# A change to a kernel

A Trainium2 kernel in Tile. Each change is traced through the code before it is run; then its result is given, and at the end why.

## The inputs

From the reference program:

~~~python
D_MODEL = 1024
BATCH = 1
SEQ = 256
DEPTH = 2
HEAD_DIM = 64
GDN_WIDTH = 3 * D_MODEL // 8
CONV_WIDTH = D_MODEL // 4
FOX_WIDTH = D_MODEL - GDN_WIDTH - CONV_WIDTH
MIX_WIDTH = GDN_WIDTH + CONV_WIDTH + FOX_WIDTH
GDN_HEADS = GDN_WIDTH // HEAD_DIM
FOX_HEADS = FOX_WIDTH // HEAD_DIM
GDN_SHORT_CONV = 4
GDN_CHUNK = 64
CONV_KERNEL = 31
FOX_BLOCK = 128
FFN_DENSE = ((8 * D_MODEL // 3 + 127) // 128) * 128
N_EXPERTS = 8
TOP_K = 2
FFN_EXPERT = 7 * D_MODEL // 2
MOE_BLOCK = 128
N_DENSE = (DEPTH + 1) // 2
N_MOE = DEPTH // 2
DEEPNORM_ALPHA = (2 * DEPTH) ** 0.25
DEEPNORM_BETA = (8 * DEPTH) ** -0.25
LN_EPS = 1e-5
NORM_EPS = 1e-6
IN_SIZES = (GDN_WIDTH, GDN_WIDTH, GDN_WIDTH, GDN_HEADS, GDN_HEADS, GDN_WIDTH,
            2 * CONV_WIDTH,
            FOX_WIDTH, FOX_WIDTH, FOX_WIDTH, FOX_HEADS)
IN_COLS = sum(IN_SIZES)
CHUNK = 64
WINDOW = 128
WIN_CHUNKS = WINDOW // CHUNK
BAND = (WIN_CHUNKS + 1) * CHUNK
ATTN_WIDTH = D_MODEL // 2
LRU_WIDTH = D_MODEL
def setup_inputs(seed=0):
    out = dict(first_inputs(seed))
    for name, value in second_inputs(seed + 1).items():
        if name != "x":
            out[name + "_2"] = value
    return out
def setup_inputs(seed=0):
    import zlib
    import numpy as np
    out = dict(_drawn_inputs(seed))
    spreads = {}
    factors = {'gdn_norm_w': 3.478,
     'cnv_dw_b': 3.565,
     'cnv_ln_g': 3.551,
     'cnv_ln_b': 7.442,
     'gate_bias_2': 3.543,
     'attn_sinks_2': 23.894,
     'lru_ba_2': 8.0,
     'lru_bx_2': 4.388,
     'mem_norm_2': 8.0,
     'conv_b_2': 2.873,
     'ffn2_norm_2': 4.315}
    for name, (base, spread) in spreads.items():
        noise = np.random.default_rng([zlib.crc32(name.encode()), seed]).standard_normal(out[name].shape)
        drawn = base * np.exp(spread * noise) if base else spread * noise
        out[name] = jnp.asarray(drawn.astype(out[name].dtype))
    for name, factor in factors.items():
        out[name] = (out[name] * factor).astype(out[name].dtype)
    return out
~~~

## The kernel

This version passes the check below. Parts that the changes do not touch are left out, as marked.

~~~python
import math
from itertools import chain
from contextlib import ExitStack
import numpy as np
import concourse.bass as bass
import concourse.tile as tile
from concourse import mybir
F32 = mybir.dt.float32
F32R = mybir.dt.float32r
BF16 = mybir.dt.bfloat16
I32 = mybir.dt.int32
AF = mybir.ActivationFunctionType
# ... lines 13 to 16 left out
D = 1024
# ... lines 18 to 23 left out
CH = 2048
# ... lines 25 to 29 left out
    same = (j // 64) == (c // 64)
# ... lines 31 to 80 left out
def _params(inp):
    cols, rows = {}, {}
    g = lambda n: np.asarray(inp[n])
    for l in range(2):
# ... lines 85 to 90 left out
        for n in ("cnv_dw_b", "cnv_ln_g", "cnv_ln_b", "ln_mix_g", "ln_mix_b", "ln_ffn_g", "ln_ffn_b"):
# ... lines 92 to 111 left out
_SHAPES = {
    'mix_scale': (2, 1024), 'gdn_conv_w': (2, 4, 1152), 'gdn_a_log': (2, 6), 'gdn_dt_bias': (2, 6),
    'gdn_norm_w': (2, 64), 'cnv_dw_w': (2, 31, 256), 'cnv_dw_b': (2, 256), 'cnv_ln_g': (2, 256),
    'cnv_ln_b': (2, 256), 'fox_f_bias': (2, 6), 'ln_mix_g': (2, 1024), 'ln_mix_b': (2, 1024),
    'ln_ffn_g': (2, 1024), 'ln_ffn_b': (2, 1024), 'ffn1_norm_2': (2, 1024), 'mix_norm_2': (2, 1024),
    'gate_bias_2': (2, 3072), 'attn_sinks_2': (2, 8), 'conv_w_2': (2, 4, 1024), 'conv_b_2': (2, 1024),
    'lru_ba_2': (2, 1024), 'lru_bx_2': (2, 1024), 'lru_lambda_2': (2, 1024), 'mem_norm_2': (2, 1024),
    'ffn2_norm_2': (2, 1024), 'final_norm_2': (1024,),
}
_z = {k: np.zeros(s, np.float32) for k, s in _SHAPES.items()}
_c, _r = _params(_z)
P_OFF, _pa = _pack(_c, 1)
R_OFF, _ra = _pack(_r, 0)
P_N, R_N = _pa.shape[1], _ra.shape[0]
SMALL = {
    'x': (128, KD, T), 'mem': (128, KD, T), 'cst': C_ARR.shape, 'pc': (128, P_N), 'pr': (1, R_N),
    'wrt': (128, KD, NE), 'lru': (2, 2, 128, 8, 64),
}
STREAM = {
    's1': 2 * D * 3218 + 2 * D * D + 3 * D * FF,
    'sm': NE * 3 * D * FE,
    's2': 2 * (D * 6400 + 512 * D + D * D + 512 * D + D * D + D * D + 6 * D * FF),
}
RAW = 4
NG2 = 12
CS = 1024
FIRST = 768
NHL = 4
LATE = 1
MORE = 2
AHEAD = 2
FREE = 1
PRE = 4
FILL = dict(s='c'*4,g='c'*7)
WHOLE = 'wwwwwpppwww'
# ... lines 147 to 153 stand in the diff
QPERM = [0, 4, 1, 5, 2, 6, 3, 7]
class K:
    def __init__(self, tc, nc, a, ctx):
        self.tc, self.nc, self.a, self.ctx = tc, nc, a, ctx
        self.log = {s: [] for s in STREAM}
        self.pos = {s: 0 for s in STREAM}
        self.cur = None
        ep = lambda **kw: ctx.enter_context(tc.tile_pool(**kw))
        self.base = ep(name="base", bufs=1)
        self.wp = ep(name="wp", bufs=1)
        dram = ep(name="dram", bufs=1, space=bass.MemoryType.DRAM)
        self.kv = [dram.tile([128, KD, T], F32, name=f"kv{l}") for l in range(2)]
        self.kvdone, self.later = [[], []], []
        self.pm = ep(name="pm", bufs=1, space=PSUM)
        self.ph = None
        self.spare = ()
        self.more, self.nraw, self.apart, self.early = 0, 0, False, []
        self.lazy, self.nlazy, self.pin, self.free = None, 0, False, 0
    def act(self, out, in_, func, bias=0.0, scale=1.0, **kw):
        if func == AF.Copy:
            return self.nc.scalar.activation(out, in_, func, scale=scale, **kw)
        return self.nc.scalar.activation(out, in_, func, bias=bias, scale=scale, **kw)
    def tt(self, out, a, b, op):
        return self.nc.vector.tensor_tensor(out=out, in0=a, in1=b, op=op)
    def ts(self, out, a, s1, op0, s2=None, op1=None):
        if op1 is None:
            return self.nc.vector.tensor_scalar(out=out, in0=a, scalar1=s1, scalar2=None, op0=op0)
        return self.nc.vector.tensor_scalar(out=out, in0=a, scalar1=s1, scalar2=s2, op0=op0, op1=op1)
    def stt(self, out, a, s, b, op0, op1):
        return self.nc.vector.scalar_tensor_tensor(out=out, in0=a, scalar=s, in1=b, op0=op0, op1=op1)
    def mm(self, out, l, r, start, stop, **kw):
        return self.nc.tensor.matmul(out, lhsT=l, rhs=r, start=start, stop=stop, skip_group_check=True, **kw)
    def mm3(self, out, lp, rp, start, stop):
        (lh, ll), (rh, rl) = lp, rp
        self.mm(out, lh, rh, start, False)
# ... lines 189 to 272 left out
    def run_pieces(self, st, pieces, pre=None, whole=False):
        i = 0
        while i < len(pieces):
            n, j = 0, i
            while j < len(pieces) and n + pieces[j][4] <= (FIRST if pre and not i else CH):
# ... lines 278 to 284 left out
                raw = pre
            o = 0
            while whole and i < j:
                w = pieces[i][4]
                yield pieces[i], raw[:, o:o + w]
                o += w
                i += 1
            while i < j:
                w, m = 0, i
                while m < j and w + pieces[m][4] <= CS:
                    w += pieces[m][4]
                    m += 1
                hi = self.wp.tile([128, CS], F32R, name="hi", tag="hi", bufs=NHL)
                lo = self.wp.tile([128, CS], F32R, name="lo", tag="lo", bufs=NHL)
                two = (self.act(hi[:, :w], raw[:, o:o + w], AF.Copy),
                       self.tt(lo[:, :w], raw[:, o:o + w], hi[:, :w].bitcast(F32), ALU.subtract))
                self.free -= 1
                if self.pin and self.free < 0:
                    for inst in two:
                        self.tc.keep_in_program_order(inst)
                o += w
                w = 0
                for q in pieces[i:m]:
                    yield q, (hi[:, w:w + q[4]], lo[:, w:w + q[4]])
                    w += q[4]
                i = m
    def preload(self, st, pieces, m):
        i = 0
        for _ in range(m):
            n, j = 0, i
            while j < len(pieces) and n + pieces[j][4] <= CH:
                n += pieces[j][4]
                j += 1
            self.early.append((pieces[i:j], self.load_chunk(st, pieces[i:j], n)))
            i = j
    def raw(self):
# ... lines 321 to 332 stand in the diff
        off = self.pos[st]
        self.pos[st] += 128 * n
        self.log[st].append((tuple(pieces), off, n))
        raw = self.raw()
        src = self.a[st][off:off + 128 * n].rearrange("(p n) -> p n", p=128)
        self.nc.sync.dma_start(out=raw[:, :n], in_=src)
        return raw
    def bank(self, tag="mm", shape=(2, 256), dt=F32):
        return self.pm.tile([128] + list(shape), dt, name="ps_" + tag, tag=tag, bufs=PSB[tag])
    def sb(self, shape, name, dt=F32, bufs=1):
        return self.ph.tile([128] + list(shape), dt, name=name, tag=name, bufs=bufs)
    def projS(self, *args, **kw):
        for _ in self.projG(*args, **kw):
            pass
    def projG(self, st, groups, K_, rhs, evict, korder=None, hook=None, pre=None, pin=False, whole=None):
        order = korder or list(range(K_))
        pieces = self.pieces(groups, order)
        it = self.run_pieces(st, pieces, pre, whole is not None)
        i0, m = 0, 0
        self.pin, self.free = self.lazy is not None, FREE
        for g in groups:
            banks = [self.bank('mm' if j < PSB['mm'] else 'fx') for j in range((len(g) + 1) // 2)]
            for n, k in enumerate(order):
                for j in range(len(g)):
                    if pin:
                        self.pin, self.free = m % (CS // 128) == 0, 0
                    _, lp = next(it)
                    if pin:
                        self.pin = False
                    m += 1
                    if whole is not None:
                        self.mm(banks[j // 2][:, j % 2], lp, whole[:, k], (n == 0 and (j % 2 == 0)), (n == K_ - 1))
                        if m % 4 == 0 and (n, j) != (K_ - 1, len(g) - 1):
                            yield
                        continue
# ... lines 368 to 384 left out
    def projM(self, *args, **kw):
        for _ in self.projMG(*args, **kw):
            pass
    def projMG(self, st, name, idx, col0, w, K_, lhs, evict, tag="mm", pin=False, whole=None):
        pieces = [(name, idx, k * 128, col0, w) for k in range(K_)]
        it = self.run_pieces(st, pieces, None, whole is not None)
        banks = [self.bank(tag, shape=(512,)) for _ in range(2)]
        for k in range(K_):
# ... lines 393 to 398 left out
            _, rp = next(it)
# ... lines 400 to 411 left out
        st = self.bank("st", shape=(2, 2)) if st is None else st
# ... lines 413 to 456 left out
    def ln_finish(self, st, n, eps):
        m = self.small([2, 2], "ln_m")
        self.ts(m, st[:, :2, :2], 1.0 / n, ALU.mult)
        v = self.small([2], "ln_v")
        self.tt(v, m[:, :, 0], m[:, :, 0], ALU.mult)
        self.tt(v, m[:, :, 1], v, ALU.subtract)
        self.ts(v, v, 0.0, ALU.max, eps, ALU.add)
        r = self.rstd(v, "ln")
        mr = self.small([2], "ln_mr")
        self.stt(mr, m[:, :, 0], -1.0, r, ALU.mult, ALU.mult)
        b = self.bank("sm")
        for i, col in enumerate((r, mr)):
            for t in range(2):
                self.mm(b[:, i, t * 128:t * 128 + 128], col[:, t:t + 1].to_broadcast([128, 128]), self.c("ident"),
                        start=(i == 0 and t == 0), stop=True)
        return b
    def rms_finish(self, st, n=D, out=None):
# ... lines 474 to 480 left out
        R = out[0] if out else self.small([T], "R", bufs=2)
# ... lines 482 to 497 left out
        return self.tc.tile_pool(name="phase", bufs=1)
    def ffn(self, st, n1, n3, n2, idx, evict, rms=None, mid=None, mid2=None):
        box = {}
        h = self.ph.tile([128, KF, T], F32R, name="ffh", tag="ffh", bufs=1)
        l = self.ph.tile([128, KF, T], F32R, name="ffl", tag="ffl", bufs=1)
        def ev(i, n, ps):
            f = i // 2
            R = box.get('R')
# ... lines 506 to 519 left out
        self.projS(st, self.up_groups(n1, n3, idx), KD, rhs, ev)
# ... lines 521 to 534 left out
    def resid_ln(self):
        z = self.new_x("z")
        st, add = self.stats(KD, True)
        x = self.x
        def ev(c0, n, ps):
            for i in range(n):
                c = c0 + i
                self.stt(z[:, c], x[:, c], ALPHA, ps[:, i], ALU.mult, ALU.add)
                add(c, z[:, c])
        return z, st, ev
    def ln_apply(self, z, b, gname, bname, hl=True, gain=None):
        x = self.new_x("x")
        h, l = self.new_hl() if hl else (None, None)
        st, add = self.stats(KD, False) if gain else (None, None)
        def chunk(c):
            t1 = self.tmp()
            self.tt(t1, z[:, c], b[:, 0], ALU.mult)
            self.tt(t1, t1, b[:, 1], ALU.add)
            self.act(x[:, c], t1, AF.Identity, bias=self.p(bname, c), scale=self.p(gname, c))
            if hl:
                self.split(h[:, c], l[:, c], x[:, c], self.p(gain, c) if gain else None)
            if gain:
                add(c, x[:, c])
        self.lazy, self.nlazy = chunk, 0
        self.x, self.xh, self.xl = x, h, l
        return st
    def ffn_block1(self, l):
        with self.phase() as self.ph:
            z, st, ev = self.resid_ln()
            self.ffn('s1', 'ffn_w1', 'ffn_w3', 'ffn_w2', l, ev, mid=self.mem_stats,
                     mid2=(lambda: self.mem_load('b2')) if UNITS['b2'] else None)
            b = self.ln_finish(st, D, 1e-5)
            self.ln_apply(z, b, f"ln_ffn_g{l}", f"ln_ffn_b{l}")
            self.mem_units('b2')
    def resid_rms(self, scale, gain):
        z = self.new_x("z")
        st, add = self.stats(KD, False)
        x = self.x
        h, l = self.new_hl() if gain else (None, None)
        def ev(c0, n, ps):
# ... lines 575 to 580 left out
        return z, st, h, l, ev
    def softmax_T(self, segs, sink=None, scale=1.0):
# ... lines 583 to 585 left out
        pp = self.ph.tile([128, 2, T], F32, name="fp", tag="fp", bufs=2)
# ... lines 587 to 594 left out
        if sink is not None:
            es = self.small([2], "fes", bufs=4)
            self.act(es[:, :ns], m[:, :ns], AF.Exp, bias=sink)
            self.tt(sm[:, :ns], sm[:, :ns], es[:, :ns], ALU.add)
# ... lines 599 to 606 left out
        sT = self.ph.tile([128, 4, 128], F32, name="fpT", tag="fpT", bufs=3)
# ... lines 608 to 613 left out
    def mixer1(self, l, first=False):
        with self.phase() as self.ph:
            self._mixer1(l, first)
    def _mixer1(self, l, first):
# ... lines 618 to 622 left out
        qkv = [self.g2("qkv") for _ in range(3)]
# ... lines 624 to 628 left out
        def ev_qkv(first):
            def ev(i0, n, ps):
# ... lines 631 to 644 left out
            return ev
# ... lines 646 to 692 left out
        def fill(p):
            for n in p:
                if n == 'c':
                    next(stream, None)
                else:
                    for _ in range(int(n)):
# ... lines 699 to 703 left out
        self.tt(a1, a1, bc(self.r("sgn")), ALU.mult)
        le = self.small([76], "le", bufs=1)
        lr, e1 = [le[:, i:j].rearrange("p (t c) -> p t c", t=2) for i, j in ((0, 24), (24, 60))]
        self.act(e1, a1, AF.Abs)
        n = 60
        if not self.once:
            self.act(le[:, 60:], self.lam, AF.Abs)
            for i in range(2):
                self.act(self.negA[i], self.r(f"alog{i}"), AF.Exp)
            n = 76
        self.act(le[:, 24:n], le[:, 24:n], AF.Exp, scale=-1.0)
        self.ts(le[:, 24:n], le[:, 24:n], 1.0, ALU.add)
        self.ts(lr, ss, 1e-6, ALU.add)
        self.act(le[:, :n], le[:, :n], AF.Ln)
        self.ts(lr, lr, -0.5, ALU.mult)
        if not self.once:
            sp = self.lspt
            self.ts(sp, self.lam, -1.0, ALU.mult, 0.0, ALU.max)
            self.tt(sp, sp, le[:, 60:], ALU.add)
            self.ts(sp, sp, -4.0, ALU.mult)
            self.once = True
        self.stt(a1, a1, 0.0, e1, ALU.max, ALU.add)
        val = self.small([2, 18], "val", bufs=1)
        self.stt(val, a1, -1.0, bc(self.negA[l]), ALU.mult, ALU.mult)
        g, lnb, logf = val[:, :, 0:6], val[:, :, 6:12], val[:, :, 12:18]
        fill(FILL.get('l', ''))
        oS = self.gdn(l, qkv, lr, g, lnb, fill)
        fill('c' * 40)
        fill('9999')
        mh, ml = self.new_hl()
        self.fox(l, fq, fk, fv, logf, mh, ml)
        self.conv_norm(l, G)
        self.act(G, G, AF.Silu)
        for i in range(2):
            self.split(mh[:, 3 + i], ml[:, 3 + i], G[:, 3 + i], self.p(f"mix_scale{l}", 3 + i))
# ... lines 739 to 757 stand in the diff
        return self.ph.tile([128] + list(shape), F32, name=name, tag="g2", bufs=NG2)
    def rows_r(self, src, ps_rows):
        n = src.shape[2]
        rx = self.ph.tile([128, 2, 128], F32, name="rx", tag="rx", bufs=1)
        self.nc.gpsimd.memset(rx, 0.0)
        hi = rx[:, :, 0:n]
        hr = self.small([2, 12], "rxh", F32R, bufs=1)
        self.act(hr[:, :, :n], src, AF.Copy)
        self.nc.vector.tensor_copy(out=hi, in_=hr[:, :, :n].bitcast(F32))
        self.tt(rx[:, :, 32:32 + n], src, hi, ALU.subtract)
        for t in range(2):
            self.tr(ps_rows[:, t], rx[:, t])
    def gdn_squares(self, qkv):
        ss = self.bank("sm", shape=(2, 12))
        for i in range(6):
            sq = self.tmp("zq")
            self.act(sq, qkv[i // 3][:, i % 3], AF.Square)
            for t in range(2):
                self.mm(ss[:, t, 2 * i:2 * i + 2], sq[:, t * 128:t * 128 + 128], self.c("hsel"),
                        start=(i == 0 and t == 0), stop=True)
        return ss
    def gdn(self, l, qkv, lr, g, lnb, fill):
        nc = self.nc
        q, k, v = qkv
        H = lambda i, par: 2 * i + par
        gcp = self.bank("sm", shape=(2, 12))
        for t in range(2):
            self.mm(gcp[:, t, 0:6], self.c("U64"), g[:, t], start=(t == 0), stop=True)
            self.mm(gcp[:, t, 6:12], self.c("B64"), g[:, t], start=False, stop=True)
        rv = self.small([2, 12], "rv", bufs=1)
        cb, rA = rv[:, :, 0:6], rv[:, :, 6:12]
        self.tt(cb, lr[:, :, 6:12], gcp[:, :, 0:6], ALU.subtract)
        self.stt(rA, lr[:, :, 0:6], -math.log(8.0), gcp[:, :, 0:6], ALU.add, ALU.add)
        rL = self.small([2, 6], "rL", bufs=1)
        self.tt(rL, lr[:, :, 6:12], gcp[:, :, 0:6], ALU.add)
# ... lines 793 to 798 left out
        rows = self.ph.tile([128, T], F32R, name="rows", tag="rows", bufs=1)
        self.act(rows, rp.rearrange("p t c -> p (t c)"), AF.Copy)
        def decay(kind, mask, bias):
            out = [self.g2(f"dec{t}", (2, 3, 128)) for t in range(2)]
            for i in range(3):
# ... lines 804 to 806 left out
                for par in range(2):
                    hh = kind * 6 + H(i, par)
                    self.mm(pd[:, par].rearrange("p t c -> p (t c)"), self.selc[:, hh:hh + 1].to_broadcast([128, 128]),
# ... lines 810 to 829 left out
        kbe = self.g2("kbe", (2, 6, 64))
        kd = self.g2("kd", (2, 6, 64))
        vb = self.g2("vb", (2, 6, 64))
# ... lines 833 to 847 left out
        At = [self.g2("A", (6, 128)) for _ in range(2)]
        dl = self.ph.tile([128, 12, 16], F32, name="dl", tag="dl", bufs=1)
# ... lines 850 to 854 left out
        xt = self.ph.tile([128, 12, 16], F32, name="xt16", tag="xt16", bufs=1)
        nc.vector.tensor_copy(out=xt, in_=d16)
        prod = self.ph.tile([128, 12 * 16], F32, name="xpr", tag="xpr", bufs=1)
        for i0 in range(0, 16, 2):
            dd = self.ph.tile([128, 2, 192], F32, name="dd", tag="dd", bufs=2)
# ... lines 860 to 871 left out
        X = [self.g2("X", (6, 128)) for _ in range(2)]
        XT = [self.g2("XT", (6, 128)) for _ in range(2)]
# ... lines 874 to 878 left out
        for b in LEVELS:
            for t in range(2):
# ... lines 881 to 898 left out
                n = self.ph.tile([128, 6, 2 * b], F32, name="xc", tag=f"xc{b}", bufs=2)
# ... lines 900 to 905 left out
        qg = self.g2("qg")
# ... lines 907 to 921 left out
        wT = self.g2("wT", (3, 2, 128))
        u = self.g2("u", (2, 6, 64))
# ... lines 924 to 935 left out
        vn = self.g2("vn", (2, 3, 128))
        oS = self.g2("oS", (3, T))
# ... lines 938 to 977 left out
    def gdn_out(self, l, oS, G, mh, ml):
        og = self.g2("og")
        for i in range(3):
            self.stt(og[:, i], oS[:, i], self.gnm[l][:, i:i + 1], G[:, i], ALU.mult, ALU.mult)
        for t in range(2):
# ... lines 983 to 998 left out
            self.split(mh[:, 0:3, s], ml[:, 0:3, s], og[:, :, s])
    def conv_taps(self, l, uu):
        acc = self.cv = self.ph.tile([128, 2, T], F32, name="cvacc", tag="cv", bufs=1)
# ... lines 1002 to 1009 left out
    def conv_norm(self, l, G):
        acc = self.cv
        st, add = self.stats(2, True)
        for i in range(2):
            add(i, acc[:, i])
        b = self.ln_finish(st, 256, 1e-5)
# ... lines 1016 to 1019 left out
            self.act(G[:, 3 + i], t1, AF.Identity, bias=self.p(f"cnv_ln_b{l}", i), scale=self.p(f"cnv_ln_g{l}", i))
    def fox(self, l, fq, fk, fv, logf, mh, ml):
        pc = self.bank("fx", shape=(2, 6))
        self.mm(pc[:, 0], self.c("triU"), logf[:, 0], start=True, stop=True)
        self.mm(pc[:, 1], self.c("one").to_broadcast([128, 128]), logf[:, 0], start=False, stop=False)
        self.mm(pc[:, 1], self.c("triU"), logf[:, 1], start=False, stop=True)
        cc = self.small([2, 6], "fcc", bufs=1)
        self.act(cc, pc, AF.Copy)
        pr = self.bank("fx", shape=(2, 128))
        self.rows_r(cc, pr)
        cr = self.ph.tile([128, T], F32R, name="cr", tag="cr", bufs=1)
        self.act(cr, pr.rearrange("p t c -> p (t c)"), AF.Copy)
        for i in range(3):
            PT = []
            for par in range(2):
                hp = slice(par * 64, par * 64 + 64)
                h = 2 * i + par
                ps = self.bank("mm", shape=(512,))
                segs = []
                for t, a, n in ((0, 0, 128), (1, 256, 256)):
                    qt = slice(t * 128, t * 128 + 128)
                    self.mm(ps[:, a:a + T], self.selc[:, 12 + h:13 + h].to_broadcast([128, 128]), cr, start=(t == 0),
                            stop=False)
                    self.mm(ps[:, a:a + T], cr[:, qt], self.selc[:, h:h + 1].to_broadcast([128, T]), start=False,
                            stop=False)
                    self.mm(ps[:, a + n - 128:a + n], self.identb, self.masks["mC"], start=False, stop=False)
                    self.mm(ps[:, a:a + n], fq[hp, i, qt], fk[hp, i, :n], start=False, stop=True)
                    segs.append((ps[:, a:a + n], n))
                PT.append(self.softmax_T(segs))
            po = self.bank("fx", shape=(T,))
            for par in range(2):
                h = 2 * i + par
                for t in range(2):
                    for kt in range(t + 1):
                        self.mm(po[par * 64:par * 64 + 64, t * 128:t * 128 + 128], fv[:, kt, h * 64:h * 64 + 64],
                                PT[par][t][:, kt], start=(kt == 0), stop=(kt == t))
# ... lines 1056 to 1061 stand in the diff
            return st
    def router_weights(self, l):
        sm = lambda sh, n: self.small(sh, n, bufs=1)
        g, b = (self.p(f"ln_mix_{n}{l}") for n in "gb")
        wb = sm([KD, NE], "rwb")
        self.rw9, s, self.rws = sm([KD, NE + 1], "rw9"), sm([2, NE], "rwp"), sm([2, NE], "rws")
        self.ag = sm([2, KD], "rag")
        bc = lambda v: v[:, :, None].to_broadcast([128, KD, NE])
        self.tt(self.rw9[:, :, :NE], self.wrt, bc(g), ALU.mult)
        self.nc.gpsimd.memset(self.rw9[:, :, NE:], 1.0)
        self.tt(wb, self.wrt, bc(b), ALU.mult)
        for i, w in enumerate((self.rw9[:, :, :NE], wb)):
            self.nc.vector.tensor_reduce(out=s[:, i], in_=w.rearrange("p k e -> p e k"), axis=AX.X, op=ALU.add)
        for i, v in enumerate((g, b)):
            self.ts(self.ag[:, i], v, ALPHA, ALU.mult)
        self.trib = self.base.tile([128, 2, 128], BF16, name="trib")
        self.nc.gpsimd.tensor_copy(out=self.trib[:, 0], in_=self.c("triS"))
        self.nc.gpsimd.memset(self.trib[:, 1], 1.0)
        ps = self.bank("sm", shape=(2, NE))
        self.mm(ps.rearrange("p a e -> p (a e)"), self.c("one").to_broadcast([128, 128]), s.rearrange("p a e -> p (a e)"),
                start=True, stop=True)
        self.act(self.rws, ps, AF.Copy)
    def resid_moe(self):
# ... lines 1085 to 1091 stand in the diff
                s = slice(t * 128, t * 128 + 128)
                self.mm(st[:, t, 2:11], z[:, c, s], self.rw9[:, c], start=(c == 0 and t == 0), stop=(c == KD - 1))
                if c % 4 == 0:
                    pt[t] = self.bank("sm", shape=(4, 128))
                self.tr(pt[t][:, c % 4], z[:, c, s])
                if c == 3:
                    self.act(zt[t], pt[t], AF.Copy)
            if c == 0:
                keep['q'] = self.base.tile([128, T], F32, name="sq", tag="sq", bufs=1)
                self.act(keep['q'], z[:, c], AF.Square)
                return
            zq = self.tmp("zq")
            self.act(zq, z[:, c], AF.Square)
            if c < KD - LATE:
                self.tt(keep['q'], keep['q'], zq, ALU.add)
                return
            for q in (keep['q'], zq) if c == KD - LATE else (zq,):
                for t in range(2):
                    self.mm(st[:, t, 0:1], q[:, t * 128:t * 128 + 128], self.c("one"), start=False, stop=(c == KD - 1))
        def ev(c0, n, ps):
            for c in range(c0, c0 + n):
                self.stt(z[:, c], x[:, c], ALPHA, ps[:, c - c0], ALU.mult, ALU.add)
                add(c)
        return z, (st, zt, pt), ev
    def route(self, z, st, zt, pt):
        nc = self.nc
        m = self.small([2], "ln_mu")
        self.ts(m, st[:, :, 2 + NE], 1.0 / D, ALU.mult)
        v = self.small([2], "ln_v")
        self.tt(v, m, m, ALU.mult)
        self.stt(v, st[:, :, 0], 1.0 / D, v, ALU.mult, ALU.subtract)
        self.ts(v, v, 0.0, ALU.max, 1e-5, ALU.add)
        r = self.rstd(v, "ln")
        mr = self.small([2], "ln_mr")
        self.stt(mr, m, -1.0, r, ALU.mult, ALU.mult)
        lg, wt = self.small([2, NE], "lg"), self.small([2, NE], "lgw")
        for t in range(2):
            self.stt(wt[:, t], self.rws[:, 0], mr[:, t:t + 1], self.rws[:, 1], ALU.mult, ALU.add)
            self.stt(lg[:, t], st[:, t, 2:2 + NE], r[:, t:t + 1], wt[:, t], ALU.mult, ALU.add)
        pair = lambda w, ax: (w[:, :, :, None] if ax else w[:, :, None, :]).to_broadcast([128, 2, NE, NE])
        gt, eq = self.tmp("rgt", (2, NE, NE)), self.tmp("req", (2, NE, NE))
        self.tt(eq, pair(lg, 0), pair(lg, 1), ALU.is_equal)
        low = self.c("low8").rearrange("p (a b) -> p a b", a=NE)[:, None].to_broadcast([128, 2, NE, NE])
        self.tt(eq, eq, low, ALU.mult)
        self.tt(gt, pair(lg, 0), pair(lg, 1), ALU.is_gt)
        self.tt(gt, gt, eq, ALU.add)
        place = self.small([2, NE], "place")
        nc.vector.tensor_reduce(out=place, in_=gt, axis=AX.X, op=ALU.add)
        sel = self.small([2, NE], "sel", BF16)
        self.ts(sel, place, 1.5, ALU.is_lt)
        rp = self.bank("fx", shape=(3, NE))
        for j, i, t in ((0, 0, 0), (1, 1, 0), (1, 0, 1), (2, 1, 0), (2, 1, 1)):
            self.mm(rp[:, j], self.trib[:, i], sel[:, t], start=(j == 0), stop=True)
# ... lines 1145 to 1155 stand in the diff
        for t in range(2):
            hi = part(xth, t, 1)
            self.act(hi, pt[t], AF.Identity, bias=mr[:, t:t + 1], scale=r[:, t:t + 1])
            self.tt(part(xtl, t, 1), x1[t], hi.bitcast(F32), ALU.subtract)
        rank = self.small([2, NE], "rank")
        self.stt(rank, rp[:, 0:2], 1.0, sel, ALU.add, ALU.mult)
        self.ts(rank, rank, -1.0, ALU.add)
        def rest():
            mx = self.small([2], "gmx")
            nc.vector.tensor_reduce(out=mx, in_=lg, axis=AX.X, op=ALU.max)
            bc = lambda w: w[:, :, None].to_broadcast([128, 2, NE])
            gate = self.small([2, NE], "gatee")
            self.tt(gate, lg, bc(mx), ALU.subtract)
            self.act(gate, gate, AF.Exp)
            self.tt(gate, gate, sel, ALU.mult)
            gs = self.small([2], "gsum")
            nc.vector.tensor_reduce(out=gs, in_=gate, axis=AX.X, op=ALU.add)
            nc.vector.reciprocal(gs, gs)
            self.tt(gate, gate, bc(gs), ALU.mult)
            cnt = self.small([1], "cnt")
            nc.vector.tensor_reduce(out=cnt, in_=rp[:, 2], axis=AX.X, op=ALU.max)
            cnti = self.small([1], "cnti", I32)
            nc.vector.tensor_copy(out=cnti, in_=cnt)
            return gate, cnti
        def rest2():
            b = self.bank("st")
            for i, col in enumerate((r, mr)):
                for t in range(2):
                    self.mm(b[:, i, t * 128:t * 128 + 128], col[:, t:t + 1].to_broadcast([128, 128]), self.c("ident"),
                            start=(i == 0 and t == 0), stop=True)
            acc = self.new_x("acc")
            for c in range(KD):
                self.tt(acc[:, c], z[:, c], b[:, 0], ALU.mult)
                self.tt(acc[:, c], acc[:, c], b[:, 1], ALU.add)
            return acc
        def rest3(acc):
            for c in range(KD):
                self.act(acc[:, c], acc[:, c], AF.Identity, bias=self.ag[:, 1, c:c + 1], scale=self.ag[:, 0, c:c + 1])
        tok = lambda w: w.rearrange("p t c b a -> p t (c b) a")
        return tok(xth), tok(xtl), rank, rest, rest2, rest3
    def _moe(self, l):
        nc = self.nc
        xth, xtl, rank, rest, rest2, rest3 = self.routed
        box = {}
        def gates():
            box['gate'], box['cnti'] = rest()
            return box['gate']
        def sums(n):
            if n == 0:
                box['acc'] = rest2()
            else:
                rest3(box['acc'])
            return box['acc']
        box['st'] = self.bank("st", shape=(2, 2))
        add = self.stats(KD, True, 0, box['st'])[1]
        self._experts(l, xth, xtl, rank, gates, sums, 0, add, range(SPLIT))
        gate, acc, cnti = box['gate'], box['acc'], box['cnti']
        self.preload('sm', self.up_pieces(SPLIT, 0), PRE)
        rv = nc.values_load(cnti[0:1, 0:1], min_val=0, max_val=T,
                            skip_runtime_bounds_check_because="a count of at most 256 tokens")
        early, self.early, self.apart = self.early, [], True
        pos, log = self.pos['sm'], self.log['sm']
        self.pos['sm'], self.log['sm'] = 0, []
        with self.tc.If(rv > 128):
            for es in (range(SPLIT), range(SPLIT, NE)):
                self._experts(l, xth, xtl, rank, lambda: gate, lambda n: acc, 1, None, es)
        again, self.pos['sm'], self.log['sm'] = self.log['sm'], pos, log
        self.early, self.apart = early, False
        self._experts(l, xth, xtl, rank, lambda: gate, lambda n: acc, 0, add, range(SPLIT, NE))
        assert self.log['sm'] == again
        self.mem_load('b4', 'b5')
        self.mem_units('b4')
        st = box['st']
        b = self.ln_finish(st, D, 1e-5)
        st = self.ln_apply(acc, b, f"ln_ffn_g{l}", f"ln_ffn_b{l}", gain="ffn1_norm_20")
        self.mem_units('b5')
        return st
    def up_pieces(self, e, fb, names=('moe_w1', 'moe_w3')):
        return [(n, e, k * 128, fb * 512, 512) for n in names for k in range(KD)]
    def _experts(self, l, xth, xtl, rank, gates, sums, tile_, add, es):
        nc = self.nc
        NB = FE // 512
        if tile_:
            rk = self.small([2, NE], "rank2")
            self.ts(rk, rank, -128.0 * tile_, ALU.add)
            rank = rk
        xg, st = {}, {}
        def prep(e0):
            oh = self.ph.tile([128, 2, 2, 128], F32R, name="oh", tag="oh", bufs=2)
            for t in range(2):
                for e in range(2):
                    self.ts(oh[:, t, e], self.c("iota"), rank[:, t, e0 + e:e0 + e + 1], ALU.is_equal)
            h = self.ph.tile([128, KD, 2, 128], F32R, name="xgh", tag="xgh", bufs=2)
            lo = self.ph.tile([128, KD, 2, 128], F32R, name="xgl", tag="xgl", bufs=2)
            for c in range(KD):
                ps = self.bank("sm", shape=(2, 128))
                n = 0
                for t in range(2):
                    for src in (xth, xtl):
                        self.mm(ps, src[:, t, c], oh[:, t], start=(n == 0), stop=(n == 3))
                        n += 1
                x32 = self.ph.tile([128, 2, 128], F32, name="xg32", tag="xg32", bufs=2)
                g, b = self.p(f"ln_mix_g{l}", c), self.p(f"ln_mix_b{l}", c)
                if e0 or c % 2:
                    self.act(x32, ps, AF.Identity, bias=b, scale=g)
                    self.act(h[:, c], x32, AF.Copy)
                else:
                    self.ts(x32, ps, g, ALU.mult, b, ALU.add)
                    self.act(h[:, c], ps, AF.Identity, bias=b, scale=g)
                self.tt(lo[:, c], x32, h[:, c].bitcast(F32), ALU.subtract)
            if e0 == es[0]:
                st['gate'] = gates()
            gate = st['gate']
            oht = self.ph.tile([128, 2, 2, 128], F32R, name="oht", tag="oht", bufs=2)
# ... lines 1270 to 1283 left out
        def up(e, fb):
            h, lo = xg[e][:2]
            ps = {}
            for n in ('moe_w1', 'moe_w3'):
                ps[n] = self.bank(shape=(512,))
                pieces = self.up_pieces(e, fb, (n,))
                for (_, _, r, _, _), wp in self.run_pieces('sm', pieces):
                    k = r // 128
                    self.mm3(ps[n], (h[:, k], lo[:, k]), wp, start=(k == 0), stop=(k == KD - 1))
            s = self.ph.tile([128, 4, 128], F32, name="es", tag="es", bufs=2)
# ... lines 1294 to 1297 left out
        def down(e, fb, s):
# ... lines 1299 to 1301 left out
            hh = self.ph.tile([128, 4, 128], F32R, name="hh", tag="hh", bufs=2)
            hl = self.ph.tile([128, 4, 128], F32R, name="hl", tag="hl", bufs=2)
            self.split(hh, hl, pt)
# ... lines 1305 to 1308 left out
            def part(i, w, j):
                self.mm3(st['y'][i], (hh[:, j], hl[:, j]), w, start=(fb == 0 and j == 0), stop=(end and j == 3))
            if last:
                for i in range(2):
                    pieces = [('moe_w2', e, fb * 512 + j * 128, i * 512, 512) for j in range(4)]
                    for (_, _, r, _, _), w in self.run_pieces('sm', pieces):
                        part(i, w, (r % 512) // 128)
# ... lines 1316 to 1318 left out
            for (_, _, r, _, _), w in self.run_pieces('sm', pieces):
                for i in range(2):
                    part(i, [v[:, i * 512:i * 512 + 512] for v in w], (r % 512) // 128)
# ... lines 1322 to 1324 left out
        def finish(e, i):
            oht, gs = xg[e][2:]
            yh = self.ph.tile([128, 4, 128], F32R, name="yh", tag="yh", bufs=2)
            yl = self.ph.tile([128, 4, 128], F32R, name="yl", tag="yl", bufs=2)
# ... lines 1329 to 1340 left out
        prep(es[0])
        acc = sums(0)
        pend = None
        for e in es:
            for fb in range(NB):
# ... lines 1346 to 1351 left out
                if e % 2 == 1 and fb == 2 and e + 1 in es:
                    prep(e + 1)
        down(*pend)
    def u(self, tag, name, dt=F32, shape=(T,)):
        return self.ph.tile([128] + list(shape), dt, name=name, tag=tag, bufs=NU[tag])
    def ffn_block2(self, n, l, st, gain):
        with self.phase() as self.ph:
            z, st2, h, lo, ev = None, None, None, None, None
# ... lines 1360 to 1365 left out
            z, st2, h, lo, _ = box['r']
# ... lines 1367 to 1371 left out
        st, add = self.stats(KD, False)
# ... lines 1373 to 1381 left out
    def mem_load(self, *at):
        self.mts = {}
        for l in sorted(set(l for a in at for l, _ in UNITS[a])):
            mt = self.raw().rearrange("p (k t) -> p k t", k=KD)
            self.nc.sync.dma_start(out=mt, in_=self.a['mem'])
            for k in range(KD):
                self.act(mt[:, k], mt[:, k], AF.Copy, scale=self.p(f"mem_norm_2{l}", k))
            self.mts[l] = mt
    def mem_units(self, at):
        for l, u in UNITS[at]:
            mt = self.mts[l]
            ps = self.bank("mm" if at in ("b3", "b4") else "sm")
            h = u % 2
            n = 0
            for (_, _, r, c, w), wt in self.run_pieces('s2', self.mem_pieces(l, u), whole=True):
                k = r // 128
                if u < 2:
                    self.mm(ps[:, n % 2], wt, mt[:, k], n == 0, k == KD - 1)
                else:
                    for t in range(2):
                        self.mm(ps[:, t], mt[:, k, t * 128:t * 128 + 128], wt, n == 0 and t == 0, k == KD - 1)
                n += 1
            self.kvdone[l].append(u)
            self.later.append((l, u, ps))
        if at in ("b3", "b4"):
            self.mem_evict()
# ... lines 1408 to 1415 left out
    def mem_kv(self, l):
        R, r = self.mem
        done = self.kvdone[l]
        km = [self.u("w", "km") for _ in range(4)]
        vm = [[self.u("w", "vm") for _ in range(2)] for _ in range(2)]
# ... lines 1421 to 1435 left out
        mh = [self.u("m", "mmh", F32R) for _ in range(KD)]
        ml = [self.u("m", "mml", F32R) for _ in range(KD)]
        got = set()
        def pr(k):
            if k not in got:
                got.add(k)
                for inst in self.split(mh[k], ml[k], mt[:, k], self.p(f"mem_norm_2{l}", k)):
                    self.tc.keep_in_program_order(inst)
            return mh[k], ml[k]
# ... lines 1445 to 1457 left out
    def mixer2(self, l, st):
        with self.phase() as self.ph:
            return self._mixer2(l, st)
    def _mixer2(self, l, st):
# ... lines 1462 to 1468 left out
        gi = [self.u("m", "gi") for _ in range(KD)]
# ... lines 1470 to 1475 left out
        aa = [self.u("w", "aa") for _ in range(KD)]
# ... lines 1477 to 1494 left out
        yr = [self.u("br", "yr") for _ in range(KD)]
# ... lines 1496 to 1500 left out
        self.projS('s2', [cl[i:i + 2] for i in range(0, KD, 2)], KD, self.xhl, ev_y,
                   hook=lambda: [lru(next(step)) for _ in range(2)])
        qs = [self.u("w", "qs") for _ in range(4)]
# ... lines 1504 to 1515 left out
        oh = [self.u("br", "oh", F32R) for _ in range(4)]
        ol = [self.u("br", "ol", F32R) for _ in range(4)]
        dist = self.c("dist")
        for i in range(4):
            PT = []
            for kv in range(2):
# ... lines 1522 to 1525 left out
                ss = self.ph.tile([128, 384], F32, name="ss", tag="ss", bufs=2)
# ... lines 1527 to 1545 left out
        lh = [self.u("br", "lh", F32R) for _ in range(KD)]
        ll = [self.u("br", "ll", F32R) for _ in range(KD)]
# ... lines 1548 to 1551 left out
        cq = [self.u("w", "cq") for _ in range(4)]
# ... lines 1553 to 1557 left out
        mh = [self.u("br", "mah", F32R) for _ in range(4)]
        ml = [self.u("br", "mal", F32R) for _ in range(4)]
        for i in range(4):
# ... lines 1561 to 1569 left out
            self.split(mh[i], ml[i], po)
        gates = {}
        def ev_g(c):
            def ev(i, n, ps):
# ... lines 1574 to 1577 left out
            return ev
        gcol = lambda c: [[(W, l, o['g'] + b * D + c * 128)] for b in range(3)]
        gh = [self.u("m", "gh", F32R) for _ in range(KD)]
        gl = [self.u("m", "gl", F32R) for _ in range(KD)]
        def merge(c):
            br = (('w_attn_out_2', 4, oh, ol), ('w_mem_out_2', 4, mh, ml), ('w_lru_out_2', 8, lh, ll))
            first = None
            for b, (n, K_, h_, l_) in zip((0, 2, 1), br):
                g = gates[c, b]
                def ev(i, n_, ps):
                    self.stt(g, g, 1.0, ps[:, 0], ALU.add, ALU.mult)
                self.projS('s2', [[(n, l, c * 128)]], K_, lambda k: (h_[k], l_[k]), ev)
# ... lines 1590 to 1601 left out
        z, st2, h, lo, ev = self.resid_rms(1.0, f"ffn2_norm_2{l}")
        groups = [[('w_out_2', l, c * 128) for c in range(0, 4)]] + [[('w_out_2', l, c * 128)] for c in range(4, 8)]
        self.projS('s2', groups, KD, lambda k: (gh[k], gl[k]), ev)
# ... lines 1605 to 1616 left out
        st, add = self.stats(KD, False)
# ... lines 1618 to 1620 left out
    def final(self, st, out):
        R, _ = self.rms_finish(st)
# ... lines 1623 to 1626 left out
    def lru_load(self, l):
        nc = self.nc
        w = [self.u("m", "lruw", shape=(2, 128)) for _ in range(KD)]
# ... lines 1630 to 1646 left out
        st = self.moe(1)
# ... lines 1648 to 1652 left out
def _weight(inp, name, idx):
# ... lines 1654 to 1662 left out
    if name == 'w_in_2':
        q = w[:, :512].reshape(D, 8, 64)[:, QPERM].reshape(D, 512)
        return np.concatenate([q, w[:, 512:]], 1)
    if name == 'w_attn_out_2':
        return w.reshape(8, 64, D)[QPERM].reshape(512, D)
# ... lines 1668 to 1703 left out
def kernel(**inputs):
# ... lines 1705 to 1714 left out
    return np.ascontiguousarray(y.transpose(2, 1, 0).reshape(T, D))[None]
~~~

## The check

Each version is built for the chip and then run in the instruction-level simulator with its race detector on. The run must end, and the outputs must be finite and agree with the reference within bounds. A version can fail by a data race, a semaphore race, a deadlock, NaN or inf, wrong values, a read of memory that it has not written, or a refusal by the build. The simulator fills memory that was never written with NaN and refuses most reads of bytes that still belong to an earlier tile. Tile gives a tile its slot at its first write; tiles of one tag take their slots in the order in which the code first writes them, while other ready work may be reordered; a deadlock over slots is found when the kernel is built. The race detector takes semaphore waits and drains, with what follows from them, as order. Queue order serves between TensorE's matmuls and transposes, except in the row-tile case below; on another engine it does not order a compute instruction's write after an earlier compute instruction's read, whatever the distance. It also counts as data races, when nothing orders them, two engines on one PSUM bank and 32-partition quadrant, reads included; two matmuls from different row tiles of one tiling mode into one bank and quadrant; and two Pool instructions in which different Q7 cores both read or both write the same 16 partitions, the cores being counted from each operand's start partition. A wait on an engine's compute instruction covers its earlier compute instructions. Most reads of SBUF or PSUM bytes last written under another tensor's name are refused, padding included.

## Change 1, to the kernel above

~~~diff
--- before.py
+++ after.py
@@ -147,7 +147,7 @@
 PG = 2
 SPLIT = 4
 SPARE = ('xgh', 'xgl')
-UNITS = {'b1': (), 'b2': (), 'b3': ((0, 0), (0, 1)), 'b4': ((0, 2), (0,3)), 'b5': ()}
+UNITS = {'b1': (), 'b2': (), 'b3': (), 'b4': ((0, 2),), 'b5': ((0, 3),)}
 SETUP = (2, 5)
 NU = {'br': 32, 'm': 16, 'w': 18}
 PSB = {'mm': 3, 'sm': 2, 'fx': 2, 'st': 1}
@@ -321,12 +321,12 @@
         if self.more and self.apart:
             return self.ph.tile([128, CH], F32, name="raw2", tag="raw2", bufs=self.more)
         if self.more:
+            i = self.nraw
             self.nraw += 1
-            i = self.nraw - (RAW + self.more)
-            if 0 < i <= len(self.spare):
-                t = self.spare[i - 1]
-                return self.ph.tile([128, CH], F32, name="raw3", tag=t, bufs=2)
-            if self.nraw % (RAW + self.more) == 0 or self.nraw % (RAW + self.more) > RAW:
+            if self.more <= i < self.more + len(self.spare):
+                return self.ph.tile([128, CH], F32, name="raw3", tag=self.spare[i - self.more], bufs=2)
+            i -= len(self.spare) if i >= self.more else 0
+            if i % (RAW + self.more) < self.more:
                 return self.ph.tile([128, CH], F32, name="raw2", tag="raw2", bufs=self.more)
         return self.wp.tile([128, CH], F32, name="raw", tag="raw", bufs=RAW)
     def load_chunk(self, st, pieces, n):
@@ -739,19 +739,18 @@
         self.gdn_out(l, oS, G, mh, ml)
         if l == 1:
             self.router_weights(l)
-        z, st, ev = self.resid_ln() if l == 0 else self.resid_moe()
+            self.mixed = mh, ml
+            return
+        z, st, ev = self.resid_ln()
+        self.mem_load('b1')
+        self.mix_out(l, mh, ml, ev)
+        b = self.ln_finish(st, D, 1e-5)
+        self.ln_apply(z, b, f"ln_mix_g{l}", f"ln_mix_b{l}")
+        self.mem_units('b1')
+    def mix_out(self, l, mh, ml, ev):
         order = [5, 6, 7, 3, 4, 0, 1, 2]
         groups = [[('w_out', l, c * 128) for c in range(0, 6)]] + [[('w_out', l, c * 128)] for c in range(6, 8)]
-        at = 'b1' if l == 0 else 'b3'
-        self.mem_load(at)
         self.projS('s1', groups, KD, lambda k: (mh[:, k], ml[:, k]), ev, korder=order)
-        if l == 1:
-            self.routed = self.route(z, *st)
-            self.mem_units(at)
-            return
-        b = self.ln_finish(st, D, 1e-5)
-        self.ln_apply(z, b, f"ln_mix_g{l}", f"ln_mix_b{l}")
-        self.mem_units(at)
     def g1(self, name):
         return self.ph.tile([128, 3, 128], F32, name=name, tag="g1", bufs=6)
     def g2(self, name, shape=(3, T)):
@@ -1056,6 +1055,11 @@
             self.split(mh[:, 5 + i], ml[:, 5 + i], po, self.p(f"mix_scale{l}", 5 + i))
     def moe(self, l):
         with self.phase() as self.ph:
+            z, st, ev = self.resid_moe()
+            self.mem_load('b3')
+            self.mix_out(l, *self.mixed, ev)
+            self.routed = self.route(z, *st)
+            self.mem_units('b3')
             self.more, self.nraw, self.spare = MORE, 0, SPARE
             st = self._moe(l)
             self.more = 0
@@ -1085,7 +1089,7 @@
         z = self.new_x("z")
         x = self.x
         st = self.bank("st", shape=(2, 12))
-        zt = [self.g2("zt", (4, 128)) for _ in range(2)]
+        zt = [self.ph.tile([128, 4, 128], F32, name="zt", tag="es", bufs=2) for _ in range(2)]
         pt, keep = [None, None], {}
         def add(c):
             for t in range(2):
@@ -1145,11 +1149,11 @@
         xth, xtl = self.new_hl()
         xth, xtl = [w.rearrange("p (t c) (b a) -> p t c b a", t=2, b=2) for w in (xth, xtl)]
         part = lambda w, t, h: w[:, t, 2 * h:2 * h + 2].rearrange("p c b a -> p (c b) a")
-        x1 = [self.g2("x32", (4, 128)) for _ in range(2)]
+        x1 = [self.ph.tile([128, 4, 128], F32, name="x1", tag="hh", bufs=2) for _ in range(2)]
         for t in range(2):
             self.ts(x1[t], pt[t], r[:, t:t + 1], ALU.mult, mr[:, t:t + 1], ALU.add)
         for t in range(2):
-            x0, hi = self.g2("x32", (4, 128)), part(xth, t, 0)
+            x0, hi = self.ph.tile([128, 4, 128], F32, name="x0", tag="hl", bufs=2), part(xth, t, 0)
             self.act(hi, zt[t], AF.Identity, bias=mr[:, t:t + 1], scale=r[:, t:t + 1])
             self.act(x0, zt[t], AF.Identity, bias=mr[:, t:t + 1], scale=r[:, t:t + 1])
             self.tt(part(xtl, t, 0), x0, hi.bitcast(F32), ALU.subtract)
~~~

### Trace

1. Hunks in order.
 - `UNITS`: b3 becomes empty, b4 holds unit (0,2), b5 holds (0,3). Units (0,0) and (0,1) leave the early list.
 - `raw()`: new rotation over tags `raw`, `raw2` and the spares `xgh`, `xgl`.
 - `_mixer1`: for l == 1 it returns after `self.mixed = mh, ml`. The out-projection becomes `mix_out`.
 - `moe`: `resid_moe`, `mem_load('b3')`, `mix_out`, `route` and `mem_units('b3')` now run inside the moe phase, before `self.more = MORE`.
 - `resid_moe` and `route`: `zt` moves to tag `es`, `x1` to `hh`, `x0` to `hl`, all [128,4,128] with bufs 2.

2. Does anything made in the mixer phase die before the moe phase reads it? `self.rw9`, `self.rws` and `self.ag` all come from `sm`, which calls `self.small(..., bufs=1)`. In the passing code `rest3` already read `self.ag` in the moe phase, after the mixer phase had closed, and `rest2` read `r` and `mr`, also from `small`. So `small` outlives a phase. `self.trib` is in `self.base`. `mh, ml` come from `new_hl`, as do `xth, xtl`, which crossed the same phase edge in the passing code. These reads therefore find their tiles alive.

3. Names and phases of the remaining helpers. `self.tmp("zq")`, `rgt` and `req` are made and consumed inside the current phase. The body of `tmp` is left out; if it allocates in `self.ph`, the growth is 2*8*8*4 = 512 bytes each per buffer and 1 KiB for `zq`. The pool total cannot be formed from the printed lines. `keep['q']` is in `self.base` with tag `sq`, unchanged.

4. Shared tags. Are the new tiles the right size, and do they release? `es` is `[128, 4, 128]` F32 with bufs 2, 2048 bytes a slot, and `zt` matches. `zt[0]` and `zt[1]` are written at `c == 3` and last read in `route` by `self.act(x0, zt[t], ...)`. The first expert `s` tile is written afterwards and takes a released slot. `hh` and `hl` are F32R with the same bytes. `x1[0]`, `x1[1]` are read by `self.tt(part(xtl, t, 1), x1[t], ...)` and `x0` by its own subtract. None is read after `route`: `rest`, `rest2` and `rest3` do not use them. Two tiles on two slots need no third, so no slot cycle forms. The F32 tiles are VectorE and ScalarE operands only, never matmul operands.

5. PSUM in the moved block. `st` shape (2,12) is taken in `resid_moe`; `pt[0]`, `pt[1]` fill both `sm` banks until the last `hi` lines of `route`; `rp` takes `fx`. This is the allocation order the mixer had. `box['st']` in `_moe` waits for the earlier `st`, whose last reads are in `route`. `rest2` also asks for an `st` bank, but only within `sums(0)`, while `box['st']` was allocated before it. Does that hang? A tile gets its slot at its first write, and `add` first writes `box['st']` in expert finishes after `sums(0)`. These lines are untouched, and the `rest2` bank is written first and released after `acc`.

6. `raw()` by hand, with `more` = 2 and two spares. Trips 0 and 1: `i % 6 < 2`, so `raw2`. Trip 2: tag `xgh`. Trip 3: tag `xgl`. Trip 4: i becomes 2, so `raw`; trips 5 to 7 are `raw`; trip 8 has i = 6, so `raw2`. Two `raw2` and four `raw` per six match `bufs=self.more` and `bufs=RAW`.

7. Can the earlier spares collide with `prep`? The spares were trips 7 and 8 by the old count and are now third and fourth. `prep(es[0])` stands ahead of the loop, so its `h` takes the first `xgh` slot and the raw3 tile the second. Each raw3 is 2048*4 = 8192 bytes, and `xgh` is 8*2*128*4 = 8192. `prep(e + 1)` comes at e = 1, fb = 2, dozens of chunks later; the raw3 tile is released once its `hi`/`lo` splits have read it. Those splits do not depend on that second `prep`. During `mix_out`, `self.more` is still 0, so no spare is drawn before `prep`.

8. End of `_moe`. Eight experts times seven fb times six chunks gives 336 calls outside the `If` (`self.apart` returns before the counter). `mem_load('b4', 'b5')` is trip 336: i = 334, 334 % 6 = 4, so `mt` is in `raw`. The b4 weights are trip 337, in `raw`; b5 is trip 338, i = 336, in `raw2`, read in the same phase. `mt` stays live until unit 3, which needs only one further chunk (8*256 = 2048 columns). Enough slots remain.

9. Empty b3: `mem_load` loops over nothing, and `mem_units('b3')` falls through to `mem_evict()` with an empty `self.later`. The body of `mem_evict` is left out, but `self.later` is its queue and `self.mem` was set by `mem_stats` in the earlier ffn block.

10. Unit (0,3) at b5: `ps` is an `sm` bank appended to `self.later`, and the printed condition evicts only at b3 and b4. Who stores it? No printed line does; the call would be among the left-out lines of the next block. Meanwhile `b` from `ln_finish` holds the other `sm` bank for the lazy `chunk` calls. Those chunks read `b` without needing a fresh `sm` bank in the printed lines, so `b` can be released and one bank keeps circulating. The split into evicting and deferred sites, with `"sm"` chosen for the latter, shows a later eviction was provided for. Not decidable further here.

11. `mem_kv(0)` now sees `done` = [2, 3] instead of all four. It consults `done`, and for l = 1 it must already build every unit itself, since no `UNITS` entry names l = 1. The mixed case rests on left-out lines. The s2 stream is logged per chunk, so order changes are followed, and the total bytes are unchanged.

12. Weighing. No printed line yields a certain fault. The riskiest new access is unit 3's deferred PSUM bank, whose eviction is unseen. Next are the new `es`/`hh`/`hl` tiles, closed by their last reads in `route`, and the earlier spare chunks, closed by `prep(es[0])` preceding the loop. If it fails, a stuck `sm` slot or an unwritten part of `kv` is the likely form. The forecast is a pass.

Verdict before the run: it passes the check (chance of passing: 75 in 100).

### Result

The version deadlocked.

~~~text
DeadlockException: Deadlock detected!
Tile raw2_10587 (needed by I-10488, BassTileConditionalBlock from kernel.py::1223) is waiting for a slot of tag 'raw2' (without tag= or offset=, a tile's tag is its name) of pool 'phase' (bufs=2); all of that tag's slots are held by raw2_10477, raw2_10479.
Tile raw_19547 (needed by I-19548, InstDMACopy from kernel.py::338) is waiting for a slot of tag 'raw' (without tag= or offset=, a tile's tag is its name) of pool 'wp' (bufs=4); all of that tag's slots are held by raw_10473, raw_10475, raw_19502, raw_19524.
If the tiles on a line above must be live at the same time, raise bufs= for their tag or give some of them another tag.
  line 1713, in kernel: k = _build(nc, _tile.TileContext, lambda k, out: k.run(out))
  line 1703, in _build: with tc_cls(nc) as tc:
~~~

## Trying a fix

The first line says that the `If` block needs raw2_10587 while raw2_10477 and raw2_10479 hold both `raw2` slots. Those are preloaded chunks. Four experts times seven `fb` times six chunks use trips 0 to 167, so `preload(..., PRE)` draws trips 168 to 171. Minus two spares they are 166 to 169, and modulo 6 they are 4, 5, 0, 1: two `raw`, two `raw2`. All are read only after the `If`, which draws only `raw2`. The second line follows: raw_10473 and raw_10475 are the other two preloads, raw_19502 and raw_19524 likely trips 172 and 173. The changed rotation in `raw()` set it off; the old one gave four `raw`. The repair must put all four preloads in `raw`. Shifting the rotation keeps the early `raw2` and spare trips.

~~~diff
--- before.py
+++ after.py
@@ -326,6 +326,5 @@
             if self.more <= i < self.more + len(self.spare):
                 return self.ph.tile([128, CH], F32, name="raw3", tag=self.spare[i - self.more], bufs=2)
-            i -= len(self.spare) if i >= self.more else 0
-            if i % (RAW + self.more) < self.more:
+            if i < self.more or (i > RAW + self.more and i % (RAW + self.more) >= RAW):
                 return self.ph.tile([128, CH], F32, name="raw2", tag="raw2", bufs=self.more)
         return self.wp.tile([128, CH], F32, name="raw", tag="raw", bufs=RAW)
~~~

Trips 0 and 1 stay `raw2`, 2 and 3 spares; 4 to 9 become `raw`, then 10 and 11 `raw2`, and so on. Trips 168 to 171 are 0 to 3 modulo 6, all `raw`, so the `If` finds both `raw2` slots free. Trips 336 to 338 are `raw`, three of four slots. No space is added. The remaining risk is the deferred unit (0,3), whose eviction rests on left-out lines and which the deadlock may have hidden. Chance of passing: 75 in 100.

The patched version passed the check.

The run bears out the cause: with all four preloads in `raw` the build ends and the check passes; the patched version was not run on a chip. The patch cures the fault for the check and adds no order. The word "must" in the try was too strong: the message reports both `raw2` slots held, and it does not exclude other placements of the preloads that leave both `raw2` slots free for the block. The patch gives up a piece of the new rotation: trips 4 and 5 stay `raw` and 2 and 3 stay spares, but each later `raw2` pair comes two trips after the place the change gave it, at 10 and 11 where the change had 8 and 9. From trip 8 on the tags are those of the kernel before the change. The worry over unit (0,3), a guess at left-out lines, was not borne out.

## Why change 1 failed

Tile releases a slot only after the last reader of its tile, and an `If` is scheduled as one unit. A tag drawn inside the block therefore needs slots that no reader behind the block keeps live. Here `self.apart` sends every load of the block to `raw2`. The old counter protected these lines by its phase alone: at the preload `self.nraw` was 169 to 172, remainders 1 to 4 modulo 6.

On a chip. The build stops while the instructions are being ordered, so no program exists and nothing reaches a chip.

The trace in hindsight. Step 6 ran the rotation only for trips 0 to 8 and checked that two `raw2` and four `raw` per six match the buffer counts. It assumed that the proportion was enough and that the phase of the rotation did not matter. Step 8 noted that `self.apart` returns before the counter and counted 336 calls, yet no step visited the `self.preload` line. Halving that count and applying the formula of step 6 would have shown the fault. The printed line `early, self.early, self.apart = self.early, [], True` shows that the preloaded chunks are set aside across the `If`.

Step 12 is false where it says that no printed line yields a certain fault. Its guess of a stuck `sm` slot or an unwritten part of `kv` is not borne out: the patched version keeps the lines in question and passed.

To carry over. When a change shifts the phase of a slot rotation, recompute which tags are drawn by loads that stay live across a conditional block. If the block itself needs one of those tags, check that the slots it needs are not held by tiles read only after the block.
